# A change to a kernel

A Trainium2 kernel in Tile. Each change is traced through the code before it is run; then its result is given, and at the end why.

## The inputs

From the reference program:

~~~python
D_MODEL = 1024
BATCH = 1
SEQ = 1024
DEPTH = 2
GRID_W = 64
CTX_LEN = 256
EPS = 1e-6
D_FF = 4 * D_MODEL
N_MOD = 6
NA_HEADS = 8
NA_HEAD_DIM = D_MODEL // 16
NA_WIDTH = NA_HEADS * NA_HEAD_DIM
NA_KH = 8
NA_KW = 16
LRU_WIDTH = D_MODEL // 2
LRU_HEADS = 8
LRU_BLOCK = LRU_WIDTH // LRU_HEADS
LRU_CONV = 4
LRU_C = 8.0
GLA_HEADS = 4
GLA_DK = D_MODEL // 16
GLA_DV = D_MODEL // 8
GLA_KEY = GLA_HEADS * GLA_DK
GLA_VAL = GLA_HEADS * GLA_DV
GLA_RANK = 16
GLA_TAU = 16.0
GLA_CHUNK = 64
GQA_HEADS = 8
GQA_KV_HEADS = 2
GQA_HEAD_DIM = D_MODEL // 16
GQA_Q = GQA_HEADS * GQA_HEAD_DIM
GQA_KV = GQA_KV_HEADS * GQA_HEAD_DIM
Q_BLOCK = 128
ROPE_THETA = 10000.0
EVEN_IN = 3 * NA_WIDTH + 2 * LRU_WIDTH
EVEN_SPLITS = (NA_WIDTH, 2 * NA_WIDTH, 3 * NA_WIDTH, 3 * NA_WIDTH + LRU_WIDTH)
ODD_IN = 2 * GLA_KEY + 2 * GLA_VAL + 2 * GLA_RANK + GQA_Q + 2 * GQA_KV
kernel_name = 'hybrid_natten_rglru_gla_gqa_prefix'
F32 = jnp.float32
~~~

The reference program's inputs, by name, type and shape:

~~~text
x: float32 [1, 1024, 1024]
c: float32 [1, 1024]
ctx: float32 [1, 256, 1024]
c_ctx: float32 [1024]
norm1_w: float32 [2, 1024]
norm2_w: float32 [2, 1024]
w_mod: float32 [2, 1024, 6144]
b_mod: float32 [2, 6144]
w_ff1: float32 [2, 1024, 4096]
w_ff2: float32 [2, 4096, 1024]
w_in_even: float32 [1, 1024, 2560]
na_rpb: float32 [1, 8, 15, 31]
lru_conv_w: float32 [1, 4, 512]
lru_conv_b: float32 [1, 512]
lru_wa: float32 [1, 2, 8, 64, 64]
lru_ba: float32 [1, 2, 512]
lru_wx: float32 [1, 2, 8, 64, 64]
lru_bx: float32 [1, 2, 512]
lru_lambda: float32 [1, 2, 512]
w_out_even: float32 [1, 1024, 1024]
w_in_odd: float32 [1, 1024, 2336]
gla_wa2: float32 [1, 2, 16, 256]
gla_ba: float32 [1, 2, 256]
gla_norm_w: float32 [1, 128]
gqa_q_norm_w: float32 [1, 64]
gqa_k_norm_w: float32 [1, 64]
w_out_odd: float32 [1, 1024, 1024]
final_norm_w: float32 [1024]
~~~

## The kernel

This version passes the check below. Parts that the changes do not touch are left out, as marked.

~~~python
from contextlib import ExitStack
from itertools import chain
import numpy as np
import concourse.bass as bass
import concourse.tile as tile
from concourse import mybir
from concourse._compat import with_exitstack
F32 = mybir.dt.float32
F32R = mybir.dt.float32r
I32 = mybir.dt.int32
AF = mybir.ActivationFunctionType
OP = mybir.AluOpType
PSUM = bass.MemoryType.PSUM
DRAM = bass.MemoryType.DRAM
D = 1024
NL = 1024
NC = 256
KT = 8
EPS = 1e-6
NEG = -1e30
CH = [(0, 512), (512, 512), (1024, 256)]
R_N1, R_N2, R_FN, R_CW, R_CB, R_BA, R_BX, R_LAM, R_GB, R_GN, R_QN, R_KN, R_END = (
    0, 16, 32, 40, 56, 60, 68, 76, 84, 88, 89, 90, 91)
class Emit:
    def __init__(self, ctx, tc, A, out, dbg):
# ... lines 26 to 28 left out
        self.cp = e(tc.tile_pool(name="const", bufs=1))
        self.sp = e(tc.tile_pool(name="slots", bufs=45))
        self.fp = e(tc.tile_pool(name="stage", bufs=2))
        self.tp = e(tc.tile_pool(name="temps", bufs=6))
        self.yp = e(tc.tile_pool(name="tiny", bufs=8))
        self.pp = e(tc.tile_pool(name="psum", bufs=8, space=PSUM))
        self.dp = e(tc.tile_pool(name="scratch", bufs=1, space=DRAM))
# ... lines 36 to 40 left out
    def mark(self, s):
        if 'mark' in self.dbg:
            self.dbg['mark'](s)
    def nm(self, s):
        self.n += 1
        return f"{s}{self.n}"
    def S(self, shape, dt=F32, name="s"):
        return self.sp.tile(shape, dt, name=self.nm(name), tag="s", padded_shape=None)
    def T(self, shape, dt=F32, name="t"):
        return self.tp.tile(shape, dt, name=self.nm(name), tag="t")
    def Y(self, shape, name="y"):
        return self.yp.tile(shape, F32, name=self.nm(name), tag="y")
    def C(self, shape, dt=F32, name="c"):
        return self.cp.tile(shape, dt, name=self.nm(name))
    def P(self, shape=(128, 512)):
        return self.pp.tile(list(shape), F32, name=self.nm("ps"), tag="ps")
    def w_plan(self, items):
        self.wplan += items
    def w_dma(self, i):
        key, ap, shape = self.wplan[i]
        st = self.fp.tile([128] + list(shape), F32, name=self.nm("wst"), tag="ws")
        self.nc.sync.dma_start(st, ap)
        self.wstate[i] = (st, shape)
    def w_split(self, i):
        st, shape = self.wstate[i]
        hi = self.S([128] + list(shape), F32R, name="whi")
        lo = self.S([128] + list(shape), F32R, name="wlo")
        self.nc.scalar.copy(hi, st)
        self.nc.gpsimd.tensor_tensor(lo, st, hi.bitcast(F32), op=OP.subtract)
        self.wstate[i] = (hi, lo)
    def w_ahead(self, n_split, n_dma):
        end = len(self.wplan)
        while self.wsp < min(end, self.wpos + n_split):
            self.w_load(self.wsp + 1)
            self.w_split(self.wsp)
            self.wsp += 1
        self.w_load(min(self.wsp + n_dma, self.wpos + n_split + n_dma))
    def w_load(self, upto):
        while self.wd < min(len(self.wplan), upto):
            self.w_dma(self.wd)
            self.wd += 1
    def w_take(self, key, n_split=1, n_dma=2):
        assert self.wplan[self.wpos][0] == key, (key, self.wplan[self.wpos][0])
        i = self.wpos
        self.w_ahead(1, 0)
        self.wpos += 1
        self.w_ahead(n_split, n_dma)
        return self.wstate.pop(i)
    def mm3(self, ps, w, u, start, stop):
        t = self.nc.tensor
        t.matmul(ps, w[0], u[0], start=start, stop=False)
        t.matmul(ps, w[0], u[1], start=False, stop=False)
        t.matmul(ps, w[1], u[0], start=False, stop=stop)
    def split(self, hi, lo, src, scale=None):
        if scale is None:
            self.nc.scalar.copy(hi, src)
            self.nc.vector.tensor_tensor(lo, src, hi.bitcast(F32), op=OP.subtract)
        else:
            self.nc.scalar.activation(hi, src, AF.Copy, scale=scale)
            self.nc.vector.scalar_tensor_tensor(lo, src, scale, hi.bitcast(F32),
                                                op0=OP.mult, op1=OP.subtract)
class Act:
    def __init__(self, E, nk, ctx=True):
        self.E, self.t, self.nk = E, {}, nk
    def tile(self, k, c):
        key = (k, c) if c < 2 else (k // 2, 2)
        if key not in self.t:
            shape = [128, 2, 512] if c < 2 else [128, 2, 2, 256]
            self.t[key] = self.E.S(shape, F32R, name="act")
        return self.t[key]
    def part(self, k, c, i):
        t = self.tile(k, c)
        return t[:, i, :] if c < 2 else t[:, k % 2, i, :]
    def both(self, k, c, lo=0, n=None):
        n = n or CH[c][1]
        return self.part(k, c, 0)[:, lo:lo + n], self.part(k, c, 1)[:, lo:lo + n]
class Res:
    def __init__(self, E, nk, ctx=True):
        self.lat = [E.S([128, 1024], name="hl") for _ in range(nk)]
        self.ctx = [E.S([128, 4, 256], name="hc") for _ in range((nk + 3) // 4)] if ctx else None
    def part(self, k, c):
        return self.lat[k][:, c * 512:c * 512 + 512] if c < 2 else self.ctx[k // 4][:, k % 4, :]
def setup(E):
    nc, A = E.nc, E.A
    E.ident = E.C([128, 128], name="ident")
# ... lines 126 to 129 left out
    E.cs = E.C([128, 8, 32], name="cs")
    nc.gpsimd.memset(E.cs, 0.0)
    E.eps = E.C([128, 1], name="eps")
    nc.vector.memset(E.eps, EPS)
    ones = E.T([128, 128])
    nc.gpsimd.memset(ones, 1.0)
    E.ones = E.C([128, 128], F32R, name="ones")
    nc.vector.tensor_copy(E.ones, ones)
    ps = E.P()
    nc.tensor.transpose(ps[:, :16], crow, E.ident[:16, :16])
    nc.scalar.activation(E.cs[:, :, 0:2].rearrange("p k v -> p v k"),
                         ps[:, :16].rearrange("p (v k) -> p v k", v=2), AF.Silu)
    E.mod = [E.C([128, 6, 8, 2], name=f"mod{l}") for l in range(2)]
    E.gain = {}
# ... lines 144 to 146 left out
    def put(r, n, ap):
        nc.sync.dma_start(rows[r:r + n, :], ap)
# ... lines 149 to 163 left out
    E.par = E.C([128, R_END], name="par")
    E.bm = E.C([128, 96], name="bm")
    return rows, brow
def params_turn(E, rows, brow):
    nc = E.nc
    ps = E.P()
    nc.tensor.transpose(ps[:, :R_END], rows, E.ident[:R_END, :R_END])
    nc.tensor.transpose(ps[:, 128:224], brow, E.ident[:96, :96])
    nc.vector.tensor_copy(E.par, ps[:, :R_END])
    nc.vector.tensor_copy(E.bm, ps[:, 128:224])
class Mods:
    def __init__(self, E, passes, ahead):
        self.E, self.plan, self.ahead = E, [p + (k,) for p in passes for k in range(KT)], ahead
        self.got, self.n = [], 0
    def load(self, n):
# ... lines 179 to 190 left out
    def run(self):
        E, nc = self.E, self.E.nc
        for i, (kind, l, j, k) in enumerate(self.plan):
            self.load(i + 1 + self.ahead)
            w, self.got[i] = self.got[i], None
            if k == 0:
                ps = E.P()
            for g in range(4):
                nc.tensor.matmul(ps[32 * g:32 * g + 32, :256], E.cs[:, k, :], w[:, 256 * g:256 * g + 256],
                                 start=k == 0, stop=k == KT - 1)
            del w
            yield
            if k < KT - 1:
                continue
            t = E.T([128, 256])
# ... lines 206 to 230 left out
def make_gain(E, l, which, a, b):
    r, j = ((R_N1, 1), (R_N2, 4))[which]
    if (l, which) not in E.gain:
        E.gain[l, which] = E.C([128, 8, 2], name="gain")
    g = E.gain[l, which]
    for v in range(2):
        E.nc.vector.scalar_tensor_tensor(g[:, a:b, v], E.mod[l][:, j, a:b, v], 1.0,
                                         E.par[:, r + 8 * l + a:r + 8 * l + b], op0=OP.add, op1=OP.mult)
def mod_part(E, src, r, u, k, c, gain, shift):
    nc = E.nc
    v = 0 if c < 2 else 1
    f = E.T([128, CH[c][1]])
    hi, lo = u.part(k, c, 0), u.part(k, c, 1)
    nc.vector.scalar_tensor_tensor(f, src, gain[:, k, v:v + 1], r, op0=OP.mult, op1=OP.mult)
    nc.scalar.activation(hi, f, AF.Identity, bias=shift[:, k, v:v + 1])
    yield
    yield
    nc.vector.scalar_tensor_tensor(lo, f, shift[:, k, v:v + 1], hi.bitcast(F32), op0=OP.add, op1=OP.subtract)
    yield
def start(E):
    nc = E.nc
    E.h_d = E.dp.tile([8, 128, 1280], F32, name="h_d")
# ... lines 253 to 265 left out
    rb = [E.S([128, 1024], name="rb"), E.T([128, 256], name="rbc")]
    for c, (t0, n) in enumerate(CH):
        nt = n // 128
        a = t0 // 128
        for i in range(a, a + nt):
            s = E.S([128, 1024], name="xsq")
            nc.scalar.activation(s, xs[i], AF.Square, accum_out=ss[:, i:i + 1])
        for k in range(KT):
            ps = E.P()
            for i in range(nt):
                nc.tensor.transpose(ps[:, i * 128:i * 128 + 128], xs[a + i][:, k * 128:k * 128 + 128], E.ident)
            if k % 2:
                nc.scalar.copy(raw.part(k, c), ps[:, :n])
            else:
                nc.vector.tensor_copy(raw.part(k, c), ps[:, :n])
    nc.scalar.activation(rs, ss, AF.Sqrt, bias=E.eps, scale=1.0 / D)
    nc.vector.reciprocal(rs, rs)
    for c, (t0, n) in enumerate(CH):
        ps = E.P()
        for i in range(n // 128):
# ... lines 286 to 291 left out
    for half in range(2):
        for _ in range(9):
            next(mods)
        if half == 0:
            E.w_ahead(2, 0)
        drain(pipe([mod_part(E, raw.part(k, c), rb[0][:, c * 512:c * 512 + 512] if c < 2 else rb[1], u, k, c,
                             E.gain[0, 0], E.mod[0][:, 0])
                    for c in range(3) for k in range(4 * half, 4 * half + 4)], 1))
# ... lines 300 to 304 left out
def proj_fm(E, w, u, cs, done):
    for c in cs:
        n = CH[c][1]
        ps = E.P()
        for k in range(KT):
            E.mm3(ps[:, :n], (w[0][:, k, :], w[1][:, k, :]), u.both(k, c), k == 0, k == KT - 1)
            if k % 2 and k < KT - 1:
                yield
        g = done(c, n, ps)
        if g is not None:
            E.bg.append(g)
        yield
def col_units(key, ap, c0, n):
    return [((key, i), ap[:, c0 + i * 128:c0 + i * 128 + 128].rearrange("(k p) o -> p k o", p=128), [8, 128])
            for i in range(n)]
def run(g):
    while True:
        try:
            next(g)
        except StopIteration as e:
            return e.value
def tick(E):
    now, E.bg = E.bg, []
    now = [g for g in now if next(g, "end") != "end"]
    E.bg = now + E.bg
def store(E, dst, src, lag=4):
    def g():
        for _ in range(lag):
            yield
        E.nc.sync.dma_start(dst, src)
    E.bg.append(g())
def flush(E):
    while E.bg:
        tick(E)
def pipe(gens, gap):
    live, n, todo = [], 0, list(gens)
    while live or todo:
        if todo and n % gap == 0:
            live.append(todo.pop(0))
        live = [g for g in live if next(g, "end") != "end"]
        n += 1
        yield
def drain(g):
    for _ in g:
        pass
def lru_setup(E):
# ... lines 351 to 367 left out
    E.n8 = E.C([128, 8], name="n8")
    E.p4 = E.C([128, 8], name="p4")
    nc.vector.tensor_scalar(E.n8, s, -8.0, None, op0=OP.mult)
    nc.vector.tensor_scalar(E.p4, s, 4.0, None, op0=OP.mult)
    E.gw = []
    for half in range(2):
        f = E.S([128, 2, 2, 2, 128], name="gwf")
        nc.gpsimd.memset(f, 0.0)
        for jj in range(2):
            for d in range(2):
                for g, nm in enumerate(("lru_wa", "lru_wx")):
                    for hh in range(2):
                        h = (half * 2 + jj) * 2 + hh
# ... lines 381 to 383 left out
def lru_tile(E, j, xl, gl, ct, o_d):
# ... lines 385 to 400 left out
    R, I, A, CD = ([E.S(sh, name="lru") for _ in range(2)] for sh in ([128, 1024],) * 3 + ([128, 4, 256],))
# ... lines 402 to 452 left out
def na_bias_setup(E):
    nc = E.nc
    d = E.dp.tile([128, 135], F32, name="rpb_d")
# ... lines 456 to 461 left out
    E.rpb_d = d
    E.m1 = E.C([128, 64], name="m1")
    nc.sync.dma_start(E.m1, E.A["k_na_mask"])
    E.m2 = E.S([128, 640], name="m2")
# ... lines 466 to 496 left out
def na_head_mask(E, hd, i):
    nc, raw, b2 = E.nc, hd["b1"], hd["b2"]
    if i < 2:
        m2 = E.m2.rearrange("p (e c) -> p e c", c=64)[:, 5 * i:5 * i + 5]
        nc.gpsimd.tensor_tensor(b2[:, 5 * i:5 * i + 5], raw[:, 3 + 5 * i:8 + 5 * i], m2, op=OP.add)
    else:
        r = raw[:, 8 * i - 16:8 * i - 8]
        nc.gpsimd.tensor_tensor(r, r, E.m1[:, None, :].to_broadcast([128, 8, 64]), op=OP.add)
NA_T0 = [0, 0, 0, 1, 2, 3, 4, 4]
NA_NT = [4, 4, 5, 5, 5, 5, 4, 4]
NA_E0 = [7, 5, 0, 0, 0, 0, 3, 1]
class AttnUnit:
    def __init__(self, E, qs, pieces, vtiles, soft, groups, o_ps, fin=None):
        self.E, self.qs, self.pieces, self.vtiles, self.soft = E, qs, pieces, vtiles, soft
        self.groups, self.o_ps, self.fin = groups, o_ps, fin
        self.nt = len(vtiles)
        self.nb = (self.nt + 3) // 4
    def scores(self):
        E, nc = self.E, self.E.nc
# ... lines 516 to 527 left out
        self.nm = self.soft(pss, self.ss, self.st)
    def exp(self):
        for i, s in enumerate(self.ss):
            self.E.nc.scalar.activation(s, s, AF.Exp, bias=self.nm, accum_out=self.st[:, 5 + i:6 + i])
    def norm(self):
        nc, st = self.E.nc, self.st
        if len(self.ss) > 1:
            nc.vector.tensor_tensor(st[:, 5:6], st[:, 5:6], st[:, 6:7], op=OP.add)
        nc.vector.reciprocal(st[:, 7:8], st[:, 5:6])
        for s, n in zip(self.ss, self.groups):
            nc.gpsimd.tensor_tensor(s, s, st[:, 7:8].to_broadcast([128, n]), op=OP.mult)
        self.cols = [s[:, o:o + 128] for s, n in zip(self.ss, self.groups) for o in range(0, n, 128)]
        self.pts = []
    def turn(self, b):
        E, nc = self.E, self.E.nc
        m = min(4, self.nt - 4 * b)
        ps = E.P()
        for t in range(m):
            nc.tensor.transpose(ps[:, t * 128:t * 128 + 128], self.cols[4 * b + t], E.ident)
        pt = E.S([128, m, 2, 128], F32R, name="pt")
        src = ps[:, :m * 128].rearrange("p (t q) -> p t q", q=128)
        nc.scalar.copy(pt[:, :, 0], src)
        nc.vector.tensor_tensor(pt[:, :, 1], src, pt.bitcast(F32)[:, :, 0], op=OP.subtract)
        self.pts.append(pt)
    def values(self):
        o_ps = self.o_ps()
        for t in range(self.nt):
            self.E.nc.tensor.matmul(o_ps, self.vtiles[t], self.pts[t // 4][:, t % 4].rearrange("p a q -> p (a q)"),
                                    start=t == 0, stop=t == self.nt - 1, skip_group_check=True)
def run_attention(E, units, fill=None, lag=3):
    live = [None] * (lag + 3)
# ... lines 559 to 561 left out
        live = [next(units, None)] + live[:-1]
# ... lines 563 to 585 left out
def attn_out(E, ps, parity, dst, flip=False):
# ... lines 587 to 600 left out
class Pair:
    def __init__(self, E):
        self.E, self.ps = E, None
    def part(self, i):
        def f():
            if self.ps is None:
                self.ps = self.E.P()
            return self.ps[:, i * 256:i * 256 + 256]
        return f
# ... lines 610 to 618 left out
    def soft(pss, ss, st):
        (pa, pb), (s,) = pss, ss
        nc.vector.tensor_tensor_reduce(out=s[:, :na], in0=pa[:, :na], in1=bias[:, :na], scale=1.0, scalar=NEG,
                                       op0=OP.add, op1=OP.max, accum_out=st[:, 0:1])
        nc.vector.tensor_scalar(s[:, na + 256:], pb[:, 256:512], 1.0, None, op0=OP.mult, op1=OP.max,
                                accum_out=st[:, 2:3])
        nc.vector.tensor_tensor_reduce(out=s[:, na:na + 256], in0=pb[:, :256], in1=bias[:, na:], scale=1.0,
                                       scalar=st[:, 0:1], op0=OP.add, op1=OP.max, accum_out=st[:, 1:2])
        def neg():
            nc.vector.tensor_scalar(st[:, 3:4], st[:, 1:2], st[:, 2:3], -1.0, op0=OP.max, op1=OP.mult)
            return st[:, 3:4]
        return neg
    vt = [hd["v"][:, t] for t in range(t0, t0 + nt)] + [hd["x"][:, 3, i * 128:i * 128 + 128] for i in range(2)]
    return AttnUnit(E, q, keys, vt, soft, [na + 512], o_ps, fin)
def na_ctx_unit(E, m, hd, o_ps, fin):
    nc = E.nc
    q = tuple(hd["x"][:, i, m * 128:m * 128 + 128] for i in range(2))
    def soft(pss, ss, st):
        nc.vector.tensor_scalar(ss[0], pss[0][:, :256], 1.0, None, op0=OP.mult, op1=OP.max, accum_out=st[:, 2:3])
        def neg():
            nc.vector.tensor_scalar(st[:, 3:4], st[:, 2:3], -1.0, None, op0=OP.mult)
            return st[:, 3:4]
        return neg
    vt = [hd["x"][:, 3, i * 128:i * 128 + 128] for i in range(2)]
    return AttnUnit(E, q, [[hd["x"][:, 2]]], vt, soft, [256], o_ps, fin)
def na_attention(E, qk_d, v_d, O, head, fill=None):
# ... lines 645 to 648 left out
    def head_units(h):
# ... lines 650 to 653 left out
        def fin(pair, m):
            def f():
                rows = slice(par * 64, par * 64 + 64)
                if m < 8:
                    attn_out(E, pair.ps, par, ol[j][0][rows, (m - 1) * 128:(m + 1) * 128], True)
                else:
                    attn_out(E, pair.ps, par, ol[j][1][rows, :])
                return lambda: rest(m)
            return f
        def rest(m):
            if par == 1 and m in (3, 7, 9):
                c = (3, 7, 9).index(m)
                src = ol[j][0][:, c * 512:c * 512 + 512] if c < 2 else ol[j][1]
                E.split(O.part(j, c, 0), O.part(j, c, 1), src)
        for m in range(8):
            if m == 2 and h + 1 < 8:
# ... lines 670 to 672 left out
            if m % 2 == 0:
                pair = Pair(E)
            yield na_unit(E, h, m, hd, pair.part(m % 2), fin(pair, m) if m % 2 else None)
        pair = Pair(E)
        for m in range(2):
            yield na_ctx_unit(E, m, hd, pair.part(m), fin(pair, 9) if m else None)
    run_attention(E, (g for h in range(8) for g in head_units(h)), fill)
def mixer0_plan(E):
    wi = E.A["w_in_even"][0]
    for nm, c0, j in M0_ORDER:
        if nm == "v":
            for i in range(2):
                E.w_plan([((nm, j, i), wi[i * 512:(i + 1) * 512, c0:c0 + 256].rearrange("(k p) o -> p k o", p=128),
                           [4, 256])])
        else:
            E.w_plan([((nm, j), wi[:, c0:c0 + 128].rearrange("(k p) o -> p k o", p=128), [8, 128])])
    for c in (0, 2, 1):
        E.w_plan(col_units(("wo", c), E.A["w_out_even"][0], 0, 8))
# ... lines 691 to 693 left out
def mixer0(E, u, st):
    nc = E.nc
    o_d = [E.dp.tile([4, 128, 2, n], F32, name=E.nm("o_d")) for _, n in CH]
    qk_d = [[E.dp.tile([2, 128, 1280], F32, name=E.nm("qk_d")) for _ in range(4)] for _ in range(2)]
    v_d = E.dp.tile([2, 10, 128, 512], F32, name="v_d")
    xg = {}
    E.lrus = []
    def step_lru(n=1):
        for _ in range(n):
            while E.lrus and next(E.lrus[0], "end") == "end":
                E.lrus.pop(0)
    def sink(nm, j):
# ... lines 706 to 709 left out
        def done(c, n, ps):
            if nm in "xg":
                i = "xg".index(nm)
                dst = xg[j][i][:, c * 512:c * 512 + 512] if c < 2 else xg[j][2][:, i]
                if nm == "x":
# ... lines 715 to 717 left out
            else:
# ... lines 719 to 723 left out
                E.split(hi, lo, src, 0.125 if nm == "q" else None)
                store(E, qk_d["qk".index(nm)][j][:, :, CH[c][0]:CH[c][0] + n].rearrange("i p t -> p i t"),
                      t.bitcast(F32))
        return done
    first = [E.w_take(M0_ORDER[i][::2], 1 - i, 2) for i in range(2)]
    acc = {}
    for half in range(2):
        for c in range(3):
            n = CH[c][1]
            for k in range(4 * half, 4 * half + 4):
                for i in range(2):
                    if k == 0:
                        acc[i, c] = E.P()
                    E.mm3(acc[i, c][:, :n], (first[i][0][:, k], first[i][1][:, k]), u.both(k, c), k == 0, k == KT - 1)
        next(st, None)
    for i, (nm, _, j) in enumerate(M0_ORDER[:2]):
        done = sink(nm, j)
        for c in range(3):
# ... lines 742 to 747 left out
    def values(half):
        wv = [E.w_take(("v", half, i)) for i in range(2)]
        for t in range(10):
            c, o = (t // 4, (t % 4) * 128) if t < 8 else (2, (t - 8) * 128)
            ps = E.P()
            for k in range(KT):
                E.mm3(ps[:, :256], u.both(k, c, o, 128), (wv[k // 4][0][:, k % 4], wv[k // 4][1][:, k % 4]),
                      k == 0, k == KT - 1)
                if k == 3:
                    yield
            st = E.T([128, 4, 2, 64], F32R, name="vs")
            E.split(st[:, :, 0], st[:, :, 1], ps[:, :256].rearrange("p (h v) -> p h v", v=64))
            store(E, v_d[half, t], st.bitcast(F32).rearrange("p h i v -> p (h i v)"))
            yield
    for nm, c0, j in M0_ORDER[2:]:
        for i, _ in enumerate(values(j) if nm == "v" else proj_fm(E, E.w_take((nm, j), 2, 2), u, range(3), sink(nm, j))):
            tick(E)
            step_lru(i % 2)
# ... lines 766 to 773 left out
    O = Act(E, 8)
    fill = Mods(E, [("b", 0, j) for j in (2, 3, 4, 5)] + [("b", 1, 0), ("b", 1, 1)], 3).run()
    na_attention(E, qk_d, v_d, O, head, fill)
    drain(fill)
    for k in range(4, 8):
        for c in range(2):
            nc.sync.dma_start(O.tile(k, c).bitcast(F32), o_d[c][k - 4])
    for kk in range(2, 4):
        nc.sync.dma_start(O.tile(2 * kk, 2).bitcast(F32),
                          o_d[2][2 * kk - 4:2 * kk - 2].rearrange("k p i t -> p k i t"))
    return O
def load_res(E, ctx=True):
    h = Res(E, 8, ctx)
    nc = E.nc
    for k in range(8):
        nc.sync.dma_start(h.lat[k], E.h_d[k, :, 0:1024])
    if ctx:
        for i in range(2):
            nc.sync.dma_start(h.ctx[i], E.h_d[i * 4:i * 4 + 4, :, 1024:1280].rearrange("k p t -> p k t"))
    return h
def twice(g):
    while next(g, "end") != "end":
        next(g, None)
        yield
def step(g, n=1):
    for _ in range(n):
        if g is not None:
            next(g, None)
def out_proj(E, l, O, h, c, fill=None):
    nc = E.nc
    gate = E.mod[l][:, 2]
    v = 0 if c < 2 else 1
    for n in range(8):
        w = E.w_take((("wo", c), n), 2, 2)
        def done(c, m, ps):
            nc.vector.scalar_tensor_tensor(h.part(n, c), ps[:, :m], gate[:, n, v:v + 1], h.part(n, c),
                                           op0=OP.mult, op1=OP.add)
        for _ in proj_fm(E, w, O, [c], done):
            step(fill)
def rms_bcast(E, tiles, n, ones, inv, lag=3):
    nc = E.nc
    acc = None
    for t in tiles:
        q = E.T([128, n])
        nc.scalar.activation(q, t, AF.Square)
        if acc is None:
            acc = q
        else:
            nc.vector.tensor_tensor(acc, acc, q, op=OP.add)
        yield
    sq = E.S([128, 2, n], F32R, name="sq")
    E.split(sq[:, 0], sq[:, 1], acc)
    for _ in range(lag):
        yield
    ps = E.P()
    for i in range(2):
        nc.tensor.matmul(ps[:, :n], ones, sq[:, i], start=i == 0, stop=i == 1)
    yield
    r = E.T([128, n])
    nc.scalar.activation(r, ps[:, :n], AF.Sqrt, bias=E.eps, scale=inv)
    nc.vector.reciprocal(r, r)
    yield
    return r
def norm_mod(E, h, u, c, gain, shift):
    n = CH[c][1]
    r = yield from rms_bcast(E, [h.part(k, c) for k in range(KT)], n, E.ones, 1.0 / D)
    yield from pipe([mod_part(E, h.part(k, c), r, u, k, c, gain, shift) for k in range(KT)], 1)
def ff_ops(cs, G=2, lead=False):
    ops = []
    n = 32 // G
    for g in range(n):
        for c in cs:
            ops.append((1, g, c))
            prev = (g, cs[cs.index(c) - 1]) if c != cs[0] else (g - 1, cs[-1])
            if prev[0] >= 0:
                ops.append((2,) + prev)
    ops.append((2, n - 1, cs[-1]))
    if lead:
        a, b = cs
        ops = [(1, 0, a), (1, 1, a), (2, 0, a), (1, 0, b), (2, 1, a), (1, 1, b), (2, 0, b),
               (1, 2, a), (2, 1, b)] + [o for o in ops if o[1] > 1 and o != (1, 2, a)]
    if len(cs) == 3:
        a, b, c = cs
        g, h = n - 2, n - 1
        ops = [o for o in ops if o[1] < g and o != (2, g - 1, c)] + [
            (1, g, a), (2, g - 1, c), (1, g, b), (2, g, a), (1, h, a), (2, g, b), (1, h, b), (2, h, a),
            (1, g, c), (1, h, c), (2, h, b), (2, g, c), (2, h, c)]
    return ops
def ff_plan(E, l, ops, G=2):
    w1, w2 = E.A["w_ff1"][l], E.A["w_ff2"][l]
    seen = set()
    for kind, g, _ in ops:
        if (kind, g) in seen:
            continue
        seen.add((kind, g))
        for i in range(g * G, g * G + G):
            if kind == 1:
                ap, shape = w1[:, i * 128:(i + 1) * 128].rearrange("(k p) o -> p k o", p=128), [8, 128]
            else:
                ap, shape = w2[i * 128:(i + 1) * 128, :], [1024]
            E.w_plan([((f"w{kind}", l, i), ap, shape)])
def ff(E, l, u, h, ops, G=2, fill=None, after=None):
    nc = E.nc
    gate = E.mod[l][:, 5]
    hid, W = {}, {}
    fills = [fill] if fill is not None else []
    left = {}
    for o in ops:
        left[o[2]] = left.get(o[2], 0) + (o[0] == 2)
    pace = 2
    def tick(n):
        for _ in range(n):
            while fills and next(fills[0], "end") == "end":
                fills.pop(0)
    def ff1(g, c):
        n = CH[c][1]
        for i in range(G):
            w = W[1, g][i]
            ps = E.P()
            for k in range(KT):
                E.mm3(ps[:, :n], (w[0][:, k], w[1][:, k]), u.both(k, c), k == 0, k == KT - 1)
            r = E.T([128, n])
            nc.scalar.activation(r, ps[:, :n], AF.Relu)
            nc.gpsimd.tensor_tensor(r, r, r, op=OP.mult)
            t = (E.S if c < 2 else E.T)([128, 2, n], F32R, name="hid")
            E.split(t[:, 0], t[:, 1], r)
            hid[g, c, i] = t
            tick(2 * pace + 1 if c < 2 else pace)
    def ff2(g, c):
        n = CH[c][1]
        v = 0 if c < 2 else 1
        for o in range(8):
            ps = E.P()
            for i in range(G):
                w, t = W[2, g][i], hid[g, c, i]
                E.mm3(ps[:, :n], (w[0][:, o * 128:o * 128 + 128], w[1][:, o * 128:o * 128 + 128]),
                      (t[:, 0], t[:, 1]), i == 0, i == G - 1)
            nc.vector.scalar_tensor_tensor(h.part(o, c), ps[:, :n], gate[:, o, v:v + 1], h.part(o, c),
                                           op0=OP.mult, op1=OP.add)
            if o % 2:
                tick(pace + 1 if c < 2 else 1)
        for i in range(G):
            del hid[g, c, i]
    last = {o[:2]: i for i, o in enumerate(ops)}
    def need(i):
        if i < len(ops) and ops[i][:2] not in W:
            kind, g, _ = ops[i]
            E.w_ahead(G, 0)
            W[kind, g] = [E.w_take((f"w{kind}", l, g * G + j), 0, 0) for j in range(G)]
            E.w_load(E.wpos + 2)
    need(0)
    for i, (kind, g, c) in enumerate(ops):
        need(i + 1)
        if i + 1 == len(ops):
            E.w_ahead(2, 2)
        (ff1, ff2)[kind - 1](g, c)
        if last[kind, g] == i:
            del W[kind, g]
        left[c] -= kind == 2
        if kind == 2 and left[c] == 0 and after is not None:
            fills.append(after(c))
            pace = 1
    return fills
O_GQ, O_GK, O_GV, O_GG, O_LR, O_Q, O_K, O_V = 0, 256, 512, 1024, 1536, 1568, 2080, 2208
def gqa_setup(E):
    nc = E.nc
    b = E.T([128, 128])
    nc.vector.memset(b, 0.0)
    for h in range(2):
        nc.vector.memset(b[h * 64:h * 64 + 64, h * 64:h * 64 + 64], 1.0)
    E.blk = E.C([128, 128], F32R, name="blk")
    nc.vector.tensor_copy(E.blk, b)
def head_norm(E, ps, n, w, c, cosin, put):
    nc = E.nc
    f = E.S([128, n], name="hf")
    nc.scalar.copy(f, ps[:, :n])
    r = yield from rms_bcast(E, [f], n, E.blk, 1.0 / 64, 6)
    nc.vector.scalar_tensor_tensor(f, f, w, r, op0=OP.mult, op1=OP.mult)
    if cosin is not None:
        cos, sin = (t[:, c * 512:c * 512 + 512] for t in cosin)
        g = E.S([128, n], name="hg")
        nc.vector.stream_shuffle(g, f, [(i + 16) % 32 for i in range(32)])
        nc.gpsimd.tensor_tensor(f, f, cos, op=OP.mult)
        nc.gpsimd.tensor_tensor(g, g, sin, op=OP.mult)
        yield
        yield
        nc.vector.tensor_tensor(f, f, g, op=OP.add)
    put(f)
    yield
def gqa_unit(E, q, kl, kc, vl, vc, m, o_ps, fin):
    nc = E.nc
    qs = tuple(t[:, m * 128:m * 128 + 128] for t in q)
    pieces = [[kl[:, 0:512]], [kl[:, 512:1024]], [kc]]
    def soft(pss, ss, st):
        for i in range(3):
            n = 512 if i < 2 else 256
            dst = ss[0][:, i * 512:i * 512 + 512] if i < 2 else ss[1]
            nc.vector.tensor_scalar(dst, pss[i][:, :n], 1.0, None, op0=OP.mult, op1=OP.max,
                                    accum_out=st[:, i:i + 1])
        nc.vector.tensor_tensor(st[:, 3:4], st[:, 0:1], st[:, 1:2], op=OP.max)
        def neg():
            nc.vector.tensor_scalar(st[:, 4:5], st[:, 3:4], st[:, 2:3], -1.0, op0=OP.max, op1=OP.mult)
            return st[:, 4:5]
        return neg
    vt = [vl[:, t] for t in range(8)] + [vc[:, t] for t in range(2)]
    return AttnUnit(E, qs, pieces, vt, soft, [1024, 256], o_ps, fin)
def gqa_load(E, q_d, h):
    j, o = h // 2, (h % 2) * 64
    q = []
    for i in range(2):
        t = E.S([128, 1024], F32R, name="qst")
        for z in range(2):
            E.nc.sync.dma_start(t.bitcast(F32)[z * 64:z * 64 + 64], q_d[j][i, o:o + 64, :])
        q.append(t)
    return q
def gqa_attention(E, q_d, q0, kl, kc, vl, vc, O, fill=None):
    heads = {0: q0}
    ol = {}
    def units():
        for h in range(8):
# ... lines 994 to 997 left out
            for m in range(8):
                if m == 2 and h + 1 < 8:
                    heads[h + 1] = gqa_load(E, q_d, h + 1)
                if m % 2 == 0:
                    pair = Pair(E)
                yield gqa_unit(E, q, kl[g], kc[g], vl[g], vc[g], m, pair.part(m % 2),
                               fin(pair, m, j, par) if m % 2 else None)
    def fin(pair, m, j, par):
        def f():
            attn_out(E, pair.ps, par, ol[j][par * 64:par * 64 + 64, (m - 1) * 128:(m + 1) * 128])
            return lambda: rest(m, j, par)
        return f
    def rest(m, j, par):
        if par == 1 and m % 4 == 3:
            c = m // 4
            E.split(O.part(4 + j, c, 0), O.part(4 + j, c, 1), ol[j][:, c * 512:c * 512 + 512])
    run_attention(E, units(), fill)
def gla_dir(E, d, j, R):
# ... lines 1016 to 1020 left out
    gc, ec = R["cx"][:, 2 * d], R["cx"][:, 2 * d + 1]
    part = lambda t, tc, c: t[:, c * 512:c * 512 + 512] if c < 2 else tc
    for c in range(3):
        n = CH[c][1]
        ps = E.P()
        nc.tensor.matmul(ps[:, :n], R["wa2"][:, d, j * 128:j * 128 + 128], part(R["lr"], R["lrc"], c),
                         start=True, stop=True)
        nc.scalar.activation(part(el, ec, c), ps[:, :n], AF.Abs, bias=b)
        nc.vector.tensor_scalar(part(gl, gc, c), ps[:, :n], b, 0.0, op0=OP.add, op1=OP.min)
        yield
    for t in (el, ec):
# ... lines 1032 to 1041 left out
    for src, dst, o, nch in ((gl, el, 0, 8), (gc, ec, 8, 2)):
        for i in range(nch):
            s = slice(i * 128, i * 128 + 128)
            nc.vector.tensor_tensor_scan(dst[:, s][:, rev], R["ones"], src[:, s][:, rev], 0.0,
                                         op0=OP.mult, op1=OP.add)
        v = dst.rearrange("p (c t) -> p c t", t=128)
# ... lines 1048 to 1060 left out
    for h in range(2):
# ... lines 1062 to 1065 left out
        nc.gpsimd.memset(qz[h][z], 0.0)
        nc.vector.scalar_tensor_tensor(qz[h][o], R["qg"][j][o], 0.125, gl[o], op0=OP.mult, op1=OP.mult)
    R["qz", d], R["kin", d] = qz, el
    for _ in range(3):
# ... lines 1070 to 1073 left out
    def batch(chs):
        m = len(chs)
        ps = E.P()
        for i, ch in enumerate(chs):
            src = el[:, ch * 128:ch * 128 + 128] if ch < 8 else ec[:, (ch - 8) * 128:(ch - 8) * 128 + 128]
            nc.tensor.transpose(ps[:, i * 128:i * 128 + 128], src, E.ident)
# ... lines 1080 to 1083 left out
        pu = E.P()
        for i, ch in enumerate(chs):
            for h in range(2):
                nc.tensor.matmul(pu[64 * h:64 * h + 64, i * 128:i * 128 + 128],
                                 kt[:, i * 128 + 64 * h:i * 128 + 64 * h + 64],
                                 v[ch][:, (2 * j + h) * 128:(2 * j + h) * 128 + 128], start=True, stop=True)
        yield
        t = E.T([128, 512])
        for i, ch in enumerate(chs):
            nc.vector.tensor_scalar(t[:, i * 128:i * 128 + 128], pu[:, i * 128:i * 128 + 128],
                                    dec[:, 2, ch:ch + 1], None, op0=OP.mult)
        for i, ch in enumerate(chs):
            n = order.index(ch) + 1
            new = t[:, i * 128:i * 128 + 128]
            if n == 10:
                break
            dst = ss[:, order[n]] if order[n] < 8 else t[:, i * 128:i * 128 + 128]
            if st[0] is not None:
                nc.vector.scalar_tensor_tensor(dst, st[0], dec[:, 1, ch:ch + 1], new, op0=OP.mult, op1=OP.add)
            st[0] = dst
        yield
    order = ([8, 9] + list(range(8))) if d == 0 else ([9, 8] + list(range(7, -1, -1)))
    yield from pipe([batch(order[:2]), batch(order[2:6]), batch(order[6:])], 2)
    nc.gpsimd.tensor_tensor(ss, ss, dec[:, 0, 0:8, None].to_broadcast([128, 8, 128]), op=OP.mult)
    R["ss", d] = ss
    yield
def gla_out(E, c, head, R):
    nc = E.nc
    h = head % 2
    v, att = R["v"], R["att"]
    pss = []
    for d in range(2):
        ps = E.P()
        for i in range(4):
            ch = c * 4 + i
            nc.tensor.matmul(ps[:, i * 128:i * 128 + 128], R["kin", d][:, ch * 128:ch * 128 + 128],
                             R["qz", d][h][:, ch * 128:ch * 128 + 128], start=True, stop=True)
        pss.append(ps)
    yield
    both = E.S([128, 2, 512], name="gf")
    sg, f = both[:, 0], both[:, 1]
    nc.sync.dma_start(sg, R["sg_d"][head, :, c * 512:c * 512 + 512])
    for d in range(2):
        nc.vector.copy_predicated(att[:, d], R["tri"][:, d, None, :].to_broadcast([128, 4, 128]).bitcast(I32),
                                  pss[d].rearrange("p (i t) -> p i t", t=128))
    yield
    yield
    po = E.P()
    for i in range(4):
        ch = c * 4 + i
        o = po[:, i * 128:i * 128 + 128]
        for d in range(2):
            nc.tensor.matmul(o, R["ss", d][:, ch], R["qz", d][h][:, ch * 128:ch * 128 + 128],
                             start=d == 0, stop=False)
        for d in range(2):
            nc.tensor.matmul(o, v[ch][:, head * 128:head * 128 + 128], att[:, d, i], start=False, stop=d == 1)
    yield
    nc.scalar.copy(f, po)
    r = yield from rms_bcast(E, [f], 512, E.ones, 1.0 / 128, 5)
    nc.vector.scalar_tensor_tensor(f, f, E.par[:, R_GN:R_GN + 1], r, op0=OP.mult, op1=OP.mult)
    nc.gpsimd.tensor_tensor(f, f, sg, op=OP.mult)
    yield
    yield
    t = E.S([128, 2, 512], F32R, name="go")
    E.split(t[:, 0], t[:, 1], f)
    store(E, R["o_d"][c, head], t.bitcast(F32))
    yield
M1_ORDER = [("v", 0), ("gg", 0), ("gg", 1), ("k", 0), ("lr", 0), ("q", 0), ("gk", 0), ("q", 1), ("q", 2), ("gq", 0),
            ("q", 3), ("gv", 0), ("gv", 1), ("gk", 1), ("gq", 1), ("gg", 2), ("gg", 3)]
def mixer1_plan(E):
    wi = E.A["w_in_odd"][0]
    def unit(key, c0, n=128):
        E.w_plan([(key, wi[:, c0:c0 + n].rearrange("(k p) o -> p k o", p=128), [8, n])])
    def values(j):
        for i in range(2):
            c0 = O_GV + j * 256
            E.w_plan([(("gv", j, i), wi[i * 512:i * 512 + 512, c0:c0 + 256].rearrange("(k p) o -> p k o", p=128),
                       [4, 256])])
    at = {"k": O_K, "v": O_V, "q": O_Q, "gk": O_GK, "gq": O_GQ, "gg": O_GG}
    for nm, j in M1_ORDER:
        if nm == "gv":
            values(j)
        elif nm != "lr":
            unit((nm, j), at[nm] + j * 128)
    for c in range(2):
        E.w_plan(col_units(("wo", c), E.A["w_out_odd"][0], 0, 8))
def mixer1(E, u, norms):
    nc = E.nc
    gqa_setup(E)
    cosin = [E.S([128, 1024], name="rope") for _ in range(2)]
    for i in range(2):
        nc.sync.dma_start(cosin[i], E.A["k_rope"][:, i])
    q_d = [E.dp.tile([2, 128, 1024], F32, name=E.nm("q_d")) for _ in range(4)]
    k_d = E.dp.tile([2, 128, 1280], F32, name="k_d")
    sg_d = E.dp.tile([4, 128, 1024], F32, name="sg_d")
    o_d = E.dp.tile([2, 4, 128, 2, 512], F32, name="go_d")
    wq, wk = E.par[:, R_QN:R_QN + 1], E.par[:, R_KN:R_KN + 1]
    def spill(dst, c, n, scale=None):
        def put(f):
            t = E.S([128, 2, n], F32R, name="qkst")
            E.split(t[:, 0], t[:, 1], f, scale)
            store(E, dst[:, :, CH[c][0]:CH[c][0] + n].rearrange("i p t -> p i t"), t.bitcast(F32))
        return put
    def k_done(c, n, ps):
        return head_norm(E, ps, n, wk, c, cosin if c < 2 else None, spill(k_d, c, n))
    v_d = E.dp.tile([2, 128, 10, 128], F32, name="gv_d")
    def v_done(c, n, ps):
        f = E.S([128, n], name="vf")
        nc.scalar.copy(f, ps[:, :n])
        yield
        yield
        pt = E.P()
        for i in range(n // 128):
            nc.tensor.transpose(pt[:, i * 128:i * 128 + 128], f[:, i * 128:i * 128 + 128], E.ident)
        yield
        src = pt[:, :n].rearrange("p (t g v) -> p t g v", g=2, v=64)
        vs = E.S([128, 2, n // 128, 128], F32R, name="vs")
        for g in range(2):
            E.split(vs[:, g, :, 0:64], vs[:, g, :, 64:128], src[:, :, g])
            store(E, v_d[g, :, c * 4:c * 4 + n // 128], vs[:, g].bitcast(F32))
        yield
    def q_done(j):
        return lambda c, n, ps: head_norm(E, ps, n, wq, c, cosin, spill(q_d[j], c, n, 0.125))
    def drive(main, side=None, per=1):
        for _ in main:
            tick(E)
            step(side, per)
    def g_done(j):
        def f(c, n, ps):
            t = E.T([128, n])
            nc.scalar.activation(t, ps[:, :n], AF.Silu)
            store(E, sg_d[j, :, c * 512:c * 512 + 512], t)
        return f
    def ev(dst, cdst=None):
        def f(c, n, ps):
            nc.scalar.copy(dst[:, c * 512:c * 512 + 512] if c < 2 else cdst, ps[:, :n])
        return f
    def norm_steps():
        while norms:
            if next(norms[0], "end") == "end":
                norms.pop(0)
            yield
    R = {"sg_d": sg_d, "o_d": o_d, "kg": {}, "qg": {}, "kgc": {}, "v": {}}
    mx = E.S([128, 4, 256], name="glac")
    vt = []
    wlr = E.S([128, 8, 32], name="wlr")
    nc.sync.dma_start(wlr, E.A["w_in_odd"][0, :, O_LR:O_LR + 32].rearrange("(k p) o -> p k o", p=128))
    wt = E.S([128, 1024], name="glaw")
    R["lr"], R["lrc"] = E.S([128, 1024], name="lr"), mx[:, 0]
    R["wa2"] = wt[:, 0:512].rearrange("p (d o) -> p d o", d=2)
    R["tri"] = wt[:, 512:768].rearrange("p (d t) -> p d t", d=2)
    R["ones"] = wt[:, 768:896]
    nc.gpsimd.memset(wt[:, 0:512], 0.0)
    nc.gpsimd.memset(R["ones"], 1.0)
    for d in range(2):
        for g in range(4):
            nc.sync.dma_start(R["wa2"][32 * g + d * 16:32 * g + d * 16 + 16, d], E.A["gla_wa2"][0, d])
    nc.sync.dma_start(R["tri"], E.A["k_tri"])
    dones = [v_done, g_done(0), g_done(1)]
    ws = [E.w_take(key, 2 - i, 0) for i, key in enumerate(M1_ORDER[:3])]
    E.w_load(E.wpos + 2)
    side = norm_steps()
    for c in (0, 2, 1):
        for i in range(3):
            if i == 0 or c < 2:
                drive(proj_fm(E, ws[i], u, [c], dones[i]), side, 2)
        while len(norms) > (0, 0, 1)[c]:
            step(side)
    del ws
    def low_rank():
        for c in range(3):
            n = CH[c][1]
            ps = E.P()
            for k in range(KT):
                g = k % 4
                for i in range(2):
                    nc.tensor.matmul(ps[32 * g:32 * g + 32, :n], wlr[:, k], u.part(k, c, i).bitcast(F32),
                                     start=k < 4 and i == 0, stop=k >= 4 and i == 1)
            nc.scalar.copy(R["lr"][:, c * 512:c * 512 + 512] if c < 2 else R["lrc"], ps[:, :n])
            yield
    def values(j):
        if j == 0:
            vt.extend(E.S([128, 2, 512], name="vtok") for _ in range(5))
            R["v"].update({t: vt[t // 2][:, t % 2] for t in range(10)})
        wv = [E.w_take(("gv", j, i)) for i in range(2)]
        for t in (8, 9, 0, 1, 2, 3, 4, 5, 6, 7):
            c, o = (t // 4, (t % 4) * 128) if t < 8 else (2, (t - 8) * 128)
            ps = E.P()
            for k in range(KT):
                E.mm3(ps[:, :256], u.both(k, c, o, 128), (wv[k // 4][0][:, k % 4], wv[k // 4][1][:, k % 4]),
                      k == 0, k == KT - 1)
                if k == 3:
                    yield
            nc.scalar.copy(R["v"][t][:, j * 256:j * 256 + 256], ps[:, :256])
            yield
    def unit(nm, j):
        if nm == "gv":
            return values(j)
        if nm == "lr":
            return low_rank()
        w = E.w_take((nm, j))
        if nm == "gk":
            R["kg"][j], R["kgc"][j] = E.S([128, 1024], name="kg"), mx[:, 1 + j]
            return proj_fm(E, w, u, (2, 0, 1), ev(R["kg"][j], R["kgc"][j]))
        if nm == "gq":
            R["qg"][j] = E.S([128, 1024], name="qg")
            return proj_fm(E, w, u, range(2), ev(R["qg"][j]))
        if nm == "k":
            return proj_fm(E, w, u, range(3), k_done)
        return proj_fm(E, w, u, range(2), (q_done if nm == "q" else g_done)(j))
    cut = M1_ORDER.index(("gv", 1))
    for nm, j in M1_ORDER[3:cut]:
        drive(unit(nm, j))
    E.mark('gla')
    ready = set()
    def gla():
        for j in range(2):
            while j and not ready:
                yield
            yield from pipe([gla_dir(E, d, j, R) for d in range(2)], 2)
            if j == 0:
                R["att"] = E.S([128, 2, 4, 128], name="att")
                nc.gpsimd.memset(R["att"], 0.0)
            yield from pipe([gla_out(E, c, 2 * j + h, R) for h in range(2) for c in range(2)], 3)
    side = gla()
    for nm, j in M1_ORDER[cut:]:
        drive(unit(nm, j), side)
        if nm == "gq":
            ready.add(1)
    E.mark('gqa')
    O = Act(E, 8)
    kl, vl = [], []
    kc = E.S([128, 4, 256], F32R, name="kc")
    for g in range(2):
        kl.append(E.S([128, 1024], F32R, name="kl"))
        vl.append(E.S([128, 8, 128], F32R, name="vl"))
        nc.sync.dma_start(vl[g].bitcast(F32), v_d[g, :, 0:8])
        nc.sync.dma_start(kc.bitcast(F32)[:, 2 + g], v_d[g, :, 8:10].rearrange("p t v -> p (t v)"))
        for i in range(2):
            nc.sync.dma_start(kl[g].bitcast(F32)[i * 64:i * 64 + 64], k_d[i, g * 64:g * 64 + 64, 0:1024])
            nc.sync.dma_start(kc.bitcast(F32)[i * 64:i * 64 + 64, g], k_d[i, g * 64:g * 64 + 64, 1024:1280])
    q0 = gqa_load(E, q_d, 0)
    for _ in range(8):
        step(side)
        tick(E)
    fill = chain(twice(side), Mods(E, [("b", 1, j) for j in (2, 3, 4, 5)], 2).run())
    gqa_attention(E, q_d, q0, kl, [kc[:, g] for g in range(2)], vl,
                  [kc[:, 2 + g].rearrange("p (t v) -> p t v", t=2) for g in range(2)], O, fill)
    drain(fill)
    for c in range(2):
        for k in range(4):
            nc.sync.dma_start(O.tile(k, c).bitcast(F32), o_d[c, k])
    return O
def final(E, h, c, fw):
    nc = E.nc
    for i in range(4):
        t0 = c * 512 + i * 128
        st = E.Y([128, 8], name="fst")
        pss = []
        for b in range(2):
            ps = E.P()
            for k in range(4):
                nc.tensor.transpose(ps[:, k * 128:k * 128 + 128],
                                    h.lat[b * 4 + k][:, t0:t0 + 128], E.ident)
            q = E.T([128, 512])
            nc.scalar.activation(q, ps, AF.Square, accum_out=st[:, b:b + 1])
            pss.append(ps)
            yield
        nc.vector.tensor_tensor(st[:, 2:3], st[:, 0:1], st[:, 1:2], op=OP.add)
        nc.scalar.activation(st[:, 3:4], st[:, 2:3], AF.Sqrt, bias=E.eps, scale=1.0 / D)
        nc.vector.reciprocal(st[:, 4:5], st[:, 3:4])
        o = E.S([128, 1024], name="o")
        for b in range(2):
            nc.vector.scalar_tensor_tensor(o[:, b * 512:b * 512 + 512], pss[b], st[:, 4:5],
                                           fw[:, b * 512:b * 512 + 512], op0=OP.mult, op1=OP.mult)
        nc.sync.dma_start(E.out[0, t0:t0 + 128], o)
        yield
@with_exitstack
def kernel_body(ctx: ExitStack, tc: tile.TileContext, A, out, dbg=None, upto=99):
    E = Emit(ctx, tc, A, out, dbg)
    nc = E.nc
    def dump(h, ctxp=True):
        for k in range(8):
            nc.sync.dma_start(dbg["dbg"][k, :, 0:1024], h.lat[k])
        if ctxp:
            for i in range(2):
                nc.sync.dma_start(dbg["dbg"][i * 4:i * 4 + 4, :, 1024:1280].rearrange("k p t -> p k t"), h.ctx[i])
    E.mark('setup')
    setup(E)
    st = start(E)
    u = next(st)
    E.mark('mixer0')
    O = mixer0(E, u, st)
    del u
    if upto == 1:
        for k in range(8):
            for c in range(3):
                t = E.T([128, CH[c][1]])
                nc.vector.tensor_tensor(t, O.part(k, c, 0).bitcast(F32), O.part(k, c, 1).bitcast(F32), op=OP.add)
                nc.sync.dma_start(dbg["dbg"][k, :, CH[c][0]:CH[c][0] + CH[c][1]], t)
        return
# ... lines 1385 to 1400 left out
    def norm1(c):
        yield from norm_mod(E, h0, u1, c, E.gain[1, 0], E.mod[1][:, 0])
        for k in range(8 if c < 2 else 0):
            nc.sync.dma_start(E.h_d[k, :, c * 512:c * 512 + 512], h0.part(k, c))
    fills = ff(E, 0, u, h0, ops0, fill=norm[1], after=norm1)
    del u
# ... lines 1407 to 1409 left out
    O = mixer1(E, u1, fills)
    if upto == 5:
        for k in range(8):
            for c in range(2):
                t = E.T([128, CH[c][1]])
                nc.vector.tensor_tensor(t, O.part(k, c, 0).bitcast(F32), O.part(k, c, 1).bitcast(F32), op=OP.add)
                nc.sync.dma_start(dbg["dbg"][k, :, CH[c][0]:CH[c][0] + CH[c][1]], t)
        return
# ... lines 1418 to 1436 left out
def na_masks():
    qc = np.arange(64)
    st = np.clip(qc - 8, 0, 48)
    c = np.arange(64)
    ok = (c[None] >= st[:, None]) & (c[None] < st[:, None] + 16)
    m = np.where(ok, 0.0, NEG).astype(np.float32)
    m1 = np.concatenate([m[::-1], m[::-1]], 0)
    m2 = np.repeat(m1[:, None, :], 10, 1)
    m2[:64, 8:] = NEG
    m2[64:, 0] = NEG
    m2[64:, 9] = NEG
    return np.ascontiguousarray(m1), np.ascontiguousarray(m2.reshape(128, 640))
def constants():
    m1, m2 = na_masks()
    p = np.arange(128)
    pos = np.where((p % 64 < 32)[:, None], (np.arange(1024) // 64)[None], (np.arange(1024) % 64)[None]).astype(np.float32)
    inv = np.float32(10000.0) ** (-(np.arange(16, dtype=np.float32)) / np.float32(16))
    ang = (pos * inv[p % 16][:, None]).astype(np.float32)
    sin = np.sin(ang) * np.where(p % 32 < 16, -1.0, 1.0).astype(np.float32)[:, None]
    rope = np.stack([np.cos(ang), sin], 1).astype(np.float32)
    tri = np.stack([p[:, None] <= p[None], p[:, None] >= p[None]], 1).astype(np.float32)
    return {"k_rope": rope, "k_tri": tri, "k_ident": np.eye(128, dtype=np.float32), "k_na_mask": m1, "k_na_mask2": m2}
_INS = ["x", "c", "ctx", "c_ctx", "norm1_w", "norm2_w", "w_mod", "b_mod", "w_ff1", "w_ff2", "w_in_even", "na_rpb",
        "lru_conv_w", "lru_conv_b", "lru_wa", "lru_ba", "lru_wx", "lru_bx", "lru_lambda", "w_out_even", "w_in_odd",
        "gla_wa2", "gla_ba", "gla_norm_w", "gqa_q_norm_w", "gqa_k_norm_w", "w_out_odd", "final_norm_w"]
def kernel(**inputs):
    import concourse.bacc as bacc
    from concourse.bass_utils import run_bass_kernel_spmd
    nc = bacc.Bacc("TRN2", target_bir_lowering=False, num_devices=1)
    arrays, A = {}, {}
    for name, a in [(n, inputs[n]) for n in _INS] + list(constants().items()):
        a = np.ascontiguousarray(a)
        arrays[f"in_{name}"] = a
        A[name] = nc.dram_tensor(f"in_{name}", a.shape, mybir.dt.from_np(a.dtype), kind="ExternalInput").ap()
    out = nc.dram_tensor("out_0", (1, NL, D), F32, kind="ExternalOutput").ap()
# ... lines 1472 to 1476 left out
~~~

## The check

Each version is built for the chip and then run in the instruction-level simulator with its race detector on. The run must end, and the outputs must be finite and agree with the reference within bounds. A version can fail by a data race, a semaphore race, a deadlock, NaN or inf, wrong values, a read of memory that it has not written, or a refusal by the build. The simulator fills memory that was never written with NaN and refuses most reads of bytes that still belong to an earlier tile. Tile gives a tile its slot at its first write; tiles of one tag take their slots in the order in which the code first writes them, while other ready work may be reordered; a deadlock over slots is found when the kernel is built. The race detector takes semaphore waits and drains, with what follows from them, as order. Queue order serves between TensorE's matmuls and transposes, except in the row-tile case below; on another engine it does not order a compute instruction's write after an earlier compute instruction's read, whatever the distance. It also counts as data races, when nothing orders them, two engines on one PSUM bank and 32-partition quadrant, reads included; two matmuls from different row tiles of one tiling mode into one bank and quadrant; and two Pool instructions in which different Q7 cores both read or both write the same 16 partitions, the cores being counted from each operand's start partition. A wait on an engine's compute instruction covers its earlier compute instructions. Most reads of SBUF or PSUM bytes last written under another tensor's name are refused, padding included.

## Change 1, to the kernel above

~~~diff
--- before.py
+++ after.py
@@ -836,7 +836,7 @@
     return r
 def norm_mod(E, h, u, c, gain, shift):
     n = CH[c][1]
-    r = yield from rms_bcast(E, [h.part(k, c) for k in range(KT)], n, E.ones, 1.0 / D)
+    r = yield from rms_bcast(E, [h.part(k, c) for k in range(KT)], n, E.ones, 1.0 / D, 6)
     yield from pipe([mod_part(E, h.part(k, c), r, u, k, c, gain, shift) for k in range(KT)], 1)
 def ff_ops(cs, G=2, lead=False):
     ops = []
@@ -880,7 +880,7 @@
     left = {}
     for o in ops:
         left[o[2]] = left.get(o[2], 0) + (o[0] == 2)
-    pace = 2
+    pace = 3
     def tick(n):
         for _ in range(n):
             while fills and next(fills[0], "end") == "end":
@@ -925,7 +925,7 @@
     for i, (kind, g, c) in enumerate(ops):
         need(i + 1)
         if i + 1 == len(ops):
-            E.w_ahead(2, 2)
+            E.w_ahead(3, 2)
         (ff1, ff2)[kind - 1](g, c)
         if last[kind, g] == i:
             del W[kind, g]
@@ -1148,8 +1148,9 @@
     E.split(t[:, 0], t[:, 1], f)
     store(E, R["o_d"][c, head], t.bitcast(F32))
     yield
-M1_ORDER = [("v", 0), ("gg", 0), ("gg", 1), ("k", 0), ("lr", 0), ("q", 0), ("gk", 0), ("q", 1), ("q", 2), ("gq", 0),
-            ("q", 3), ("gv", 0), ("gv", 1), ("gk", 1), ("gq", 1), ("gg", 2), ("gg", 3)]
+M1_ORDER = [("v", 0), ("gg", 0), ("gg", 1), ("gq", 0), ("k", 0), ("lr", 0), ("q", 0), ("gk", 0), ("q", 1),
+            ("q", 2), ("q", 3), ("gv", 0), ("gv", 1), ("gk", 1), ("gq", 1), ("gg", 2), ("gg", 3)]
+M1_FIRST = 4
 def mixer1_plan(E):
     wi = E.A["w_in_odd"][0]
     def unit(key, c0, n=128):
@@ -1239,12 +1240,13 @@
         for g in range(4):
             nc.sync.dma_start(R["wa2"][32 * g + d * 16:32 * g + d * 16 + 16, d], E.A["gla_wa2"][0, d])
     nc.sync.dma_start(R["tri"], E.A["k_tri"])
-    dones = [v_done, g_done(0), g_done(1)]
-    ws = [E.w_take(key, 2 - i, 0) for i, key in enumerate(M1_ORDER[:3])]
+    R["qg"][0] = E.S([128, 1024], name="qg")
+    dones = [v_done, g_done(0), g_done(1), ev(R["qg"][0])]
+    ws = [E.w_take(key, M1_FIRST - 1 - i, 0) for i, key in enumerate(M1_ORDER[:M1_FIRST])]
     E.w_load(E.wpos + 2)
     side = norm_steps()
     for c in (0, 2, 1):
-        for i in range(3):
+        for i in range(M1_FIRST):
             if i == 0 or c < 2:
                 drive(proj_fm(E, ws[i], u, [c], dones[i]), side, 2)
         while len(norms) > (0, 0, 1)[c]:
@@ -1276,12 +1278,13 @@
                     yield
             nc.scalar.copy(R["v"][t][:, j * 256:j * 256 + 256], ps[:, :256])
             yield
+    cut = M1_ORDER.index(("gv", 1))
     def unit(nm, j):
         if nm == "gv":
             return values(j)
         if nm == "lr":
             return low_rank()
-        w = E.w_take((nm, j))
+        w = E.w_take((nm, j), 2 if (nm, j) in M1_ORDER[:cut] else 1)
         if nm == "gk":
             R["kg"][j], R["kgc"][j] = E.S([128, 1024], name="kg"), mx[:, 1 + j]
             return proj_fm(E, w, u, (2, 0, 1), ev(R["kg"][j], R["kgc"][j]))
@@ -1291,8 +1294,7 @@
         if nm == "k":
             return proj_fm(E, w, u, range(3), k_done)
         return proj_fm(E, w, u, range(2), (q_done if nm == "q" else g_done)(j))
-    cut = M1_ORDER.index(("gv", 1))
-    for nm, j in M1_ORDER[3:cut]:
+    for nm, j in M1_ORDER[M1_FIRST:cut]:
         drive(unit(nm, j))
     E.mark('gla')
     ready = set()
@@ -1307,7 +1309,7 @@
             yield from pipe([gla_out(E, c, 2 * j + h, R) for h in range(2) for c in range(2)], 3)
     side = gla()
     for nm, j in M1_ORDER[cut:]:
-        drive(unit(nm, j), side)
+        drive(unit(nm, j), side, 1 + (nm == "gg"))
         if nm == "gq":
             ready.add(1)
     E.mark('gqa')
~~~

### Trace

1. The hunks, in order.
 - `norm_mod` passes lag 6 to `rms_bcast`. This touches tag `s` (`sq`), one `ps` bank and the number of generator steps.
 - `pace` in `ff` goes from 2 to 3, so `fills` gets more ticks.
 - The last op of `ff` calls `w_ahead(3, 2)`: tags `ws` and `s`.
 - `M1_ORDER` moves `("gq", 0)` to index 3, and `M1_FIRST = 4` is new.
 - `mixer1` creates `R["qg"][0]` early, and takes four units up front.
 - The first loop runs `i` over 4.
 - `cut` is defined before `unit`, and `w_take` gets `n_split` 2 before the cut.
 - The unit loop starts at index 4.
 - `side` gets 2 steps for each main step on `gg`.

2. Lag 6: can a consumer read `u` before `norm_mod` has written it? `rms_bcast` yields 8 times for the tiles, then 6, 1 and 1, which makes 16. In `pipe` with gap 1, generator 7 enters at iteration 7 and writes `lo` on its third `next`, the tenth iteration. The last write therefore falls on step 26; with lag 3 it was 23.

3. Who supplies these steps in `ff`? The column order of `ops0` is on a left-out line. `fill=norm[1]` and mixer1's `(0, 2, 1)` suggest a=0, b=2, c=1. The first ops are then (1,0,0), (1,0,2), (2,0,0), (1,0,1). With pace 3, `tick(2 * pace + 1)` gives 7 for each `i`, so 14; the context column gives 3+3=6; `ff2` gives 4*4=16. That is 36 before `ff1(0, 1)`, against 26 needed. With the `lead` order it is 14+14+16=44. `out_proj` supplies 8 weights times 4 yields, 32 steps. All cover 26.

4. `norm1(0)` is appended after (2,h,a), and `pace` is then 1 whatever it was before. The remaining ops give 6 for (1,g,c), 6 for (1,h,c), 4 for (2,h,b), 8 for (2,g,c) and 8 for (2,h,c): 32 steps. Step 26 lies inside, so the u1 column 0 writes precede the first mixer1 projection. The opposite order (a=0, b=1, c=2) would give 2+2+8+4+4=20, below even the old 23.

5. Columns 2 and 1 of u1: `while len(norms) > (0, 0, 1)[c]` has bound 0 for c=0, so all norms are exhausted before column 2 is projected. The longer lag is absorbed there.

6. `w_ahead(3, 2)`: does the two-buffer `ws` stage jam? Its loop calls `w_load(self.wsp + 1)` and then `w_split(self.wsp)`, so each staged unit is split before a further one is needed. Afterwards two are loaded ahead, which is exactly `bufs=2`. Slots at this point: h0 10, W2 of the last group 4, hid 2, u1 at most 12 so far, three split pairs 6, `sq` 1: 35 of 45. The old `u` has no remaining reader then.

7. The four up-front takes. i=0: `w_ahead(1, 0)` finds three split already; wpos=1, and `w_ahead(3, 0)` brings wsp to 4. i=1, 2, 3 have n_split 2, 1, 0, with end points 4, 4, 4. `E.w_load(E.wpos + 2)` leaves units 4 and 5 in the two stage buffers. The keys are v, gg0, gg1, gq0. `mixer1_plan` walks the same `M1_ORDER`, so the assertion in `w_take` holds. "lr" is not planned and not taken.

8. Slots in that first phase, as a question of deadlock: h0.lat 8, u1 20, cosin 2, `wlr` and `wt` 2, weights 8, `qg` 1 make 41; `vf` and `vs` make 43. h0.ctx is finished by the time column 1 is modulated, and u1 column 1 is not fully allocated while `sq` for that column lives. `lr` and `mx` get no slot yet, because they are first written in `low_rank`. Each lat tile's last readers (modulation, `h_d` store) need no later slot beyond the u1 tile of the same k. This stays under 45.

9. `R["qg"][0]`: who writes it? `ev(R["qg"][0])` runs for c=0 and c=1 through `dones[3]`, as `dst[:, c * 512:c * 512 + 512]`, and both halves are full. c=2 runs only i=0, so `cdst=None` is never used. `"qg": {}` is in `R` before the assignment. The reader in `gla_dir` starts only at `side = gla()`. The same ScalarE copy from PSUM to SBUF is used as before, so there is no new operand kind.

10. `unit("gq", 0)` is no longer called: the slice `M1_ORDER[M1_FIRST:cut]` begins at ("k", 0). No second `qg` is created. ("gq", 1) still lies after the cut and still does `ready.add(1)`. `cut` is assigned before `unit` runs.

11. `n_split` 2 before the cut: at ("q", 1) the live tiles are u1 20, cosin 2, wt, lr, mx, kg0, qg0 5, weights 6: 33. `head_norm` keeps `hf` plus one of `sq`, `hg` or `qkst` at a time, over about four columns in flight: 8 more, 41. At ("q", 3) the two gv0 pairs are split, which `values` then takes; at its second take the total is 6 again (two `wv` pairs and one ahead), as with `n_split` 1. After the cut `n_split` is 1, so the tightest phase, gla_dir with j=0 beside gv1, keeps its weight count.

12. `side` at 2 steps on gg: can j=1 of gla start too early? The steps before gg2 are 20 for gv1, 12 for gk1, 8 for gq1, unchanged at 40. `ready` is set before gg2, and kg1, qg1 are written by then. Up to 32 steps follow instead of 16. If gla_dir j=1 overlaps gg3: u1 columns 0 and 1 take 16, vt 5, wt/lr/mx 3, kg1/qg1 2, weights 4, which makes 30. The dirs' el, gl and two qz each give 8, att and a shared `cx` 2: 40. The `gla_dir` allocations are partly left out, so this is an estimate. The j=0 equivalent is about 20+5+3+2+6+9=45 and is not altered, so the j=1 overlap is the lighter one.

13. Ordering of reuse: `R["att"]`, `R["kin", d]` and `R["qz", d]` are rebound only after the `gla_out` pipe for j=0 ends, since `yield from` is sequential. Faster stepping does not reorder that generator. Stores to `sg_d[j]` for gg2 and gg3: `gla_out` heads 2 and 3 load them at j=1. gg3's last `store` has lag 4, and the load must be emitted later. After gg3 come 8 `step`/`tick` pairs, so the store appears within them. Before `gla_out` j=1, gla_dir must run in full; j=0 needs two pipes first. Each `gla_out` passes 1+1+1 steps, 8 in `rms_bcast` (1+5+1+1), 2 and 1: 14. Three gaps of 3 bring the pipe to about 23. The dirs take at least 15 steps each time, so j=1 outputs begin no earlier than step 53. Head 2 (gg2) is stored by about main step 52 at side step 60 in the slowest reading. Is a load at 53 possible, then?

14. Correcting step 13 with the printed yields of `gla_dir`: 3 gates, at least 3 in `for _ in range(3)`, and the three batches piped at gap 2 with several yields each, about 9, and a final one; further yields are in left-out lines. With gap 2 between dirs it is 18 or more, probably over 20. Then j=1's first `gla_out` falls at 18+23+18=59 or later, and its `sg` load one step after that. gg2 column 0 is stored at main step 48 (side step 56), column 1 at about main step 52 (side 64), and the load for column 1 comes 3 steps after the first, at 63 or later. Head 3 follows 6 steps later still, against gg3 stores at main steps 56 and 60 (side 72 and beyond). The margin hinges on the hidden yields: the scan section and `for t in (el, ec)` would add steps. The printed lines show no early load for certain.

15. Weighing. The data flow, keys and slot counts close. The riskiest access is the `sg_d` load in `gla_out` for heads 2 and 3, whose store now has fewer main steps ahead of it; next is slot pressure in tag `s`. What holds the first back is the sequential `yield from pipe(...)` over j, with hidden yields in `gla_dir` deciding its width. If it fell short, scratch DRAM would be read before it was written. The forecast is a pass, with moderate doubt.

Verdict before the run: it passes the check (chance of passing: 70 in 100).

### Result

The version passed the check.

## Why change 1 passed

A near version deadlocked:

~~~text
DeadlockException: Deadlock detected!
Tile sq2562_15587 (needed by I-15588, InstTensorCopy from kernel.py::96) is waiting for a slot of tag 's' of pool 'slots' (bufs=45); all of that tag's slots are held by act2308_14005, act2310_14009, act2314_14030, act2316_14035, act2320_14056, act2322_14061, act2326_14082, act2328_14087, act2378_14301, act2382_14320, act2386_14337, act2390_14353, act2406_14445, act2408_14449, act2410_14454, act2412_14459, act2414_14464, act2416_14469, act2418_14474, act2420_14479, cx2538_15436, el2537_15435, el2543_15462, gl2536_15434, gl2542_15461, glac2359_14214, glaw2361_14217, hf2545_15473, hf2552_15538, k [cut]
[cut]
~~~

From that version to this one:

~~~diff
--- before.py
+++ after.py
@@ -1150,5 +1150,5 @@
     yield
 M1_ORDER = [("v", 0), ("gg", 0), ("gg", 1), ("gq", 0), ("k", 0), ("lr", 0), ("q", 0), ("gk", 0), ("q", 1),
-            ("gv", 0), ("q", 2), ("gv", 1), ("q", 3), ("gk", 1), ("gq", 1), ("gg", 2), ("gg", 3)]
+            ("q", 2), ("q", 3), ("gv", 0), ("gv", 1), ("gk", 1), ("gq", 1), ("gg", 2), ("gg", 3)]
 M1_FIRST = 4
 def mixer1_plan(E):
@@ -1279,5 +1279,5 @@
             nc.scalar.copy(R["v"][t][:, j * 256:j * 256 + 256], ps[:, :256])
             yield
-    cut = M1_ORDER.index(("q", 2))
+    cut = M1_ORDER.index(("gv", 1))
     def unit(nm, j):
         if nm == "gv":
~~~

The tightest place is tag `s` (`bufs=45`) when `side = gla()` starts. The near version set `cut = M1_ORDER.index(("q", 2))`, so `("q", 2)` and `("q", 3)` were driven with `side`. `head_norm` then asked for `hf`, `sq`, `hg` and `qkst` while `gla_dir` held its own tiles. The message shows that mix: twenty `act`, `cx2538`, `el2537`, `el2543`, `gl2536`, `gl2542`, `glac`, `glaw`, `hf2545` and `hf2552`, with `sq2562` refused. It is likely the `sq` of a q2 column; the holder list is cut off, so the full 45 cannot be summed.

Here all four `q` units come before `("gv", 0)`, and `cut = M1_ORDER.index(("gv", 1))`. The last `head_norm` gets its first tick at the last yield of q3. It reaches `put` on tick 12 (rms_bcast yields 1+6+1+1, then 2), and its store issues on tick 17, the 16th tick of gv0. `values(0)` gives 20 ticks, so no `hf`, `sq` or `qkst` lives into the `gla` phase, and `cosin` has no reader left.

The rule is from the check: first writes within a tag keep code order, and a slot cycle is found at build.

On a chip. No chip run of this version is shown, and a pass in the simulator leaves that open.

The trace in hindsight. The forecast was right, but its reasons only partly cover the deciding point. Step 11 came nearest, through weight counts; it never showed that the `head_norm` tiles are gone at `cut`, and did not add the five `vt` tiles in gv0.
Step 13, "1+1+1 steps", "14": the yields are 1+2+1, then 8, 2 and 1, making 15. "about 23": `pipe` yields 25 times. "at side step 60": main step 52 is side step 40+24=64. Step 14 carries the 23 on: with 25 its 59 and 63 become 61 and 65. Step 13 is also wrong that `R["att"]` is rebound: it is made once, under `if j == 0:`, and j=1 reuses the same tile.
Steps 3 and 4 rest on a guessed column order; steps 12 and 14 on hidden `gla_dir` lines, and step 12 adds no slot for `ss`. The pass settles, for the checker, the slot doubt and the `sg_d` store-before-load doubt.

To carry over. When projection units are reordered around the point where a second generator starts sharing a slot tag, count the ticks until the deferred tails of earlier units free their tiles, and compare them with the ticks before that start.
